# A change to a kernel

A Trainium2 kernel in Tile. Each change is traced through the code before it is run; then its result is given, and at the end why.

## The inputs

From the reference program:

~~~python
D_MODEL = 1024
BATCH = 1
SEQ = 256
DEPTH = 2
GRID_W = 64
CTX_LEN = 256
N_ADA = 9
D_FF = 2816
NORM_EPS = 1e-6
RET_HEADS = 8
RET_QK_DIM = 64
RET_V_DIM = 128
RET_CHUNK = 128
RET_ROPE_BASE = 10000.0
ATT_HEADS = 8
ATT_KV_HEADS = 2
ATT_HEAD_DIM = 64
ATT_GROUP = ATT_HEADS // ATT_KV_HEADS
WINDOW = 128
ATT_BLOCK = 128
ROPE_BASE = 10000.0
RWKV_HEADS = 8
RWKV_HEAD_DIM = 64
DECAY_LORA = 64
AAA_LORA = 64
MV_LORA = 32
GATE_LORA = 128
RWKV_GN_EPS = 64e-5
RWKV_DECAY_SCALE = 0.6065306597126334
RET_QK_W = RET_HEADS * RET_QK_DIM
RET_V_W = RET_HEADS * RET_V_DIM
ATT_Q_W = ATT_HEADS * ATT_HEAD_DIM
ATT_KV_W = ATT_KV_HEADS * ATT_HEAD_DIM
RWKV_W = RWKV_HEADS * RWKV_HEAD_DIM
RWKV_SPLITS = (RWKV_W, RWKV_W, RWKV_W, DECAY_LORA, DECAY_LORA, AAA_LORA, AAA_LORA, GATE_LORA)
RWKV_IN = sum(RWKV_SPLITS)
N_BRANCH = 3
IN_SPLITS = (RET_QK_W, RET_QK_W, RET_V_W, RET_V_W, ATT_Q_W, ATT_KV_W, ATT_KV_W, RWKV_IN, N_BRANCH * D_MODEL)
N_IN = sum(IN_SPLITS)
~~~

The reference program's inputs, by name, type and shape:

~~~text
x: float32 [1, 256, 1024]
c: float32 [1, 1024]
ctx: float32 [1, 256, 1024]
c_ctx: float32 [1024]
ada_w: float32 [2, 1024, 9216]
ada_b: float32 [2, 9216]
norm_w: float32 [2, 3, 1024]
ffn1_w_in: float32 [2, 1024, 5632]
ffn1_w_out: float32 [2, 2816, 1024]
ffn2_w_in: float32 [2, 1024, 5632]
ffn2_w_out: float32 [2, 2816, 1024]
mix_w_in: float32 [2, 1024, 8832]
ret_decay_logit: float32 [2, 2, 8]
att_q_norm: float32 [2, 64]
att_k_norm: float32 [2, 64]
att_sink: float32 [2, 8]
rwkv_shift: float32 [2, 3, 1920]
rwkv_w0: float32 [2, 2, 512]
rwkv_w_up: float32 [2, 2, 64, 512]
rwkv_a0: float32 [2, 2, 512]
rwkv_a_up: float32 [2, 2, 64, 512]
rwkv_g_up: float32 [2, 128, 512]
rwkv_k_k: float32 [2, 512]
rwkv_k_a: float32 [2, 512]
rwkv_r_k: float32 [2, 8, 64]
rwkv_v0: float32 [1, 512]
rwkv_v_down: float32 [1, 1024, 32]
rwkv_v_up: float32 [1, 32, 512]
rwkv_gn_w: float32 [2, 512]
rwkv_gn_b: float32 [2, 512]
w_branch_ret: float32 [2, 1024, 1024]
w_branch_att: float32 [2, 512, 1024]
w_branch_rwkv: float32 [2, 512, 1024]
w_out: float32 [2, 1024, 1024]
~~~

## The kernel

This version passes the check below. Parts that the changes do not touch are left out, as marked.

~~~python
import numpy as np
from contextlib import ExitStack
import concourse.bass as bass
import concourse.tile as tile
from concourse import mybir
F32 = mybir.dt.float32
F32R = mybir.dt.float32r
BF16 = mybir.dt.bfloat16
I32 = mybir.dt.int32
AF = mybir.ActivationFunctionType
ALU = mybir.AluOpType
AX = mybir.AxisListType
PSUM = bass.MemoryType.PSUM
DRAM = bass.MemoryType.DRAM
D = 1024
KT = 8
FT = 22
# ... lines 18 to 23 stand in the diff
def grp(src, n0):
    return [(src, kt, n0 + j) for kt in range(KT) for j in range(2)]
def plan_ffn(wi, wo):
    out = []
    for hf in range(2):
        for p in range(hf * HF, hf * HF + HF):
            out.append((f"g{p}", fm(wi, p)))
            out.append((f"u{p}", fm(wi, FT + p)))
# ... lines 32 to 58 stand in the diff
    for n in range(KT):
# ... lines 60 to 66 stand in the diff
    def take(s, key):
        k, b = s.plan[s.at]
        assert k == key, (k, key)
        s.at += 1
        r = list(range(s.pos, s.pos + len(b)))
# ... lines 72 to 91 stand in the diff
    pp = es.enter_context(tc.tile_pool(name="pp", bufs=1, space=PSUM))
    dp = es.enter_context(tc.tile_pool(name="dp", bufs=1, space=DRAM))
# ... lines 94 to 102 stand in the diff
        if dbg is not None and name in dbg:
            SP.dma_start(out=O[name], in_=ap)
    def const(name):
        t = mk(list(I[name].shape), "c_" + name)
        SP.dma_start(out=t, in_=I[name])
        return t
    CS = (slice(0, 256), slice(256, 512))
    def span(S):
        return slice(S[0] * 256, S[-1] * 256 + 256)
    ident = const("ident")
# ... lines 113 to 117 left out
        PE.matmul(o, w[0], h[0], start=start, stop=False)
        PE.matmul(o, w[0], h[1], start=False, stop=False)
        PE.matmul(o, w[1], h[0], start=False, stop=stop)
    def rsqrt(y, x):
        p, n = x.shape
        p0 = RS0[0]
        a = mk([128, 64], "rs_i", 2, I32)[p0:p0 + p, :n]
        b = mk([128, 64], "rs_t", 2)[p0:p0 + p, :n]
        V.tensor_scalar(a, x.bitcast(I32), 1, None, ALU.logical_shift_right)
        V.tensor_scalar(y.bitcast(I32), a, -1.0, float(0x5f3759df), ALU.mult, ALU.add)
        for _ in range(3):
            V.tensor_tensor(b, y, y, ALU.mult)
            V.scalar_tensor_tensor(b, b, -0.5, x, ALU.mult, ALU.mult)
            V.scalar_tensor_tensor(y, b, 1.5, y, ALU.add, ALU.mult)
    RS0 = [0]
    st = {}
    def split(dst, src, scale=None):
        if scale is None:
            A.copy(dst[0], src)
            V.tensor_sub(dst[1], src, dst[0].bitcast(F32))
        else:
            A.activation(dst[0], src, AF.Copy, scale=scale)
            V.scalar_tensor_tensor(dst[1], src, scale, dst[0].bitcast(F32), ALU.mult, ALU.subtract)
# ... lines 141 to 153 left out
        raw = mk([128, 1024], "m", 4)
        SP.dma_start(out=raw, in_=I["ada"][l, m * 8 + kt])
# ... lines 156 to 173 left out
    def norm(l, j, base, S, fine=None):
        tt = [q for s in S for q in (2 * s, 2 * s + 1)]
        ssq = st["ssq"]
        p1 = ps("mm")
# ... lines 178 to 184 left out
        bc = ps("mm")
        for q in tt:
            PE.matmul(bc[:, q * 128:q * 128 + 128], rs[:, q:q + 1].to_broadcast([128, 128]), ident, start=True, stop=True)
        sc = mk([128, 8, 2], "nA", 2)
# ... lines 189 to 191 left out
        H = []
# ... lines 193 to 206 left out
    def hl(h, c):
        return h[:, 0, c], h[:, 1, c]
    def dense(W, key, H, c, o):
        bl = W.take(key)
        for j, t in enumerate(bl):
            mm3(o[:, c], W.get(t), hl(H[j], c), j == 0, j == len(bl) - 1)
# ... lines 213 to 219 stand in the diff
        tasks = list(tasks)
        per = -(-len(tasks) // 20)
        for hf in range(2):
            hid = []
            for j in range(HF):
                p = hf * HF + j
                pg, pu = ps("mm"), ps("mm")
                dense(W, f"g{p}", H, c, pg)
                dense(W, f"u{p}", H, c, pu)
# ... lines 229 to 235 stand in the diff
                    t()
                tasks = tasks[per:]
            if hf == 0:
                V.tensor_scalar(gate, mods[l, base + 2], 0.5, None, ALU.mult)
            for n in range(KT):
                po = ps("mm")
# ... lines 242 to 253 left out
    def layer_consts(l, st):
        vec = mk([128, 85], "vec", 1)
        SP.dma_start(out=vec, in_=I["vec"][l])
        st["vec"] = vec
        rv = mk([128, 152], "rowv", 1)
        SP.dma_start(out=rv, in_=I["rowv"][l].partition_broadcast(128))
# ... lines 260 to 264 left out
        A.activation(u, u, AF.Exp, scale=-1.0)
# ... lines 266 to 274 left out
        lg = mk([128, 16], "lg", 1)
        V.scalar_tensor_tensor(lg, q, -2.0, u, ALU.mult, ALU.add)
        lg256 = mk([128, 16], "lg256", 1)
# ... lines 278 to 287 stand in the diff
        for g in range(4):
            SP.dma_start(out=rot[g * 32:g * 32 + 32, c], in_=q[(g ^ 1) * 32:(g ^ 1) * 32 + 32, c])
        V.tensor_tensor(q[:, c], q[:, c], st["cos"][:, c], ALU.mult)
        V.tensor_tensor(rot[:, c], rot[:, c], st["sin"][:, c], ALU.mult)
        V.tensor_tensor(q[:, c], q[:, c], rot[:, c], ALU.add)
        return q
    def ret_decay(h, st):
# ... lines 295 to 311 stand in the diff
        dense(W, f"rq{p}", H, c, o)
        q = rope_fm(o, c, st)
        o = ps("mm")
        dense(W, f"rk{p}", H, full, o)
# ... lines 316 to 318 left out
        for half in range(2):
            o = ps("mm")
# ... lines 321 to 324 left out
            ov = o.rearrange("p (a d) -> p a d", d=128)
            mu = mk([128, 4], "mu", 2)
            V.tensor_reduce(mu, ov, axis=AX.X, op=ALU.add)
            V.tensor_scalar(mu, mu, -1.0 / 1024, None, ALU.mult)
# ... lines 329 to 375 stand in the diff
        c = span(S)
        for n in range(KT):
            o = ps("mm")
            dense(W, f"bra{n}", outs[:4], c, o)
            if n % 2 == 0:
                M.append(mk([128, 2, 512], "m", 4))
            A.copy(m_view(M, n, c), o[:, c])
    def gate(W, key, H, c):
        o = ps("mm")
# ... lines 385 to 388 left out
    def ret_branch_b(W, H, outs, S, M, n):
        c = span(S)
        g = gate(W, f"gr{n}", H, c)
        o = ps("mm")
        dense(W, f"brb{n}", outs[4:], c, o)
        m = m_view(M, n, c)
        V.tensor_tensor(m, m, o[:, c], ALU.add)
        V.scalar_tensor_tensor(m, g[:, c], 1.0, m, ALU.add, ALU.mult)
    def branch(W, gk, bk, H, outs, S, M, n):
        c = span(S)
        g = gate(W, gk, H, c)
        o = ps("mm")
        dense(W, bk, outs, c, o)
        V.scalar_tensor_tensor(g[:, c], g[:, c], 1.0, o[:, c], ALU.add, ALU.mult)
# ... lines 403 to 409 stand in the diff
        rv = st["rowv"]
        V.tensor_scalar(rv[:, 24:88], rv[:, 24:88], 0.125, None, ALU.mult)
        st["sink"], st["wq"], st["wk"] = rv[:, 16:24], rv[:, 24:88], rv[:, 88:152]
        st["tab"] = []
        for j, w in enumerate((st["wq"], st["wk"])):
            tb = ph[:, 384 + j * 256:640 + j * 256].rearrange("p (x t f) -> p x t f", x=4, t=2)
            w1 = w[:, 0:32].unsqueeze(1).to_broadcast([128, 2, 32])
            w2 = w[:, 32:64].unsqueeze(1).to_broadcast([128, 2, 32])
            V.tensor_tensor(tb[:, 0], tr[:, 0], w1, ALU.mult)
            V.tensor_tensor(tb[:, 1], tr[:, 1], w2, ALU.mult)
            V.tensor_tensor(tb[:, 2], tr[:, 1], w1, ALU.mult)
            V.tensor_tensor(tb[:, 3], tr[:, 0], w2, ALU.mult)
            st["tab"].append(tb)
    def att_tok(W, H, bl, half):
        o = ps("mm")
# ... lines 425 to 429 left out
    def qk_norm(o, nh, half, j, st):
        nc_ = nh * 64
        src = o.rearrange("p (t x) -> p t x", t=2)[:, :, 0:nc_]
# ... lines 433 to 435 left out
        ss = mk([128, 2, 4], "ass", 2)
        rr = mk([128, 2, 4], "arr", 2)
# ... lines 438 to 467 left out
    def att_kv(W, H, st):
        bl = W.take("akv")
        kt_ = ps("mm")
        vt = ft()
        for half in range(2):
            o = att_tok(W, H, bl, half)
            z = qk_norm(o, 2, half, 1, st)
            for t in range(2):
                q = half * 2 + t
                PE.transpose(kt_[:, q * 128:q * 128 + 128], z[:, t * 256:t * 256 + 128], ident)
                A.copy(vt[:, q * 128:q * 128 + 128], o[:, t * 256 + 128:t * 256 + 256])
        kT = ft()
        A.copy(kT, kt_)
        st["kT"], st["v"] = kT, vt
    def att_q(W, H, grp_, S, st, outs):
        bl = W.take(f"aq{grp_}")
        c = span(S)
        qT = [ft(), ft()]
        for half in S:
            o = att_tok(W, H, bl, half)
            z = qk_norm(o, 4, half, 0, st)
            pt = ps("mm")
            for pr in range(2):
                for t in range(2):
                    PE.transpose(pt[:, pr * 256 + t * 128:pr * 256 + t * 128 + 128], z[:, t * 256 + pr * 128:t * 256 + pr * 128 + 128], ident)
            for pr in range(2):
                A.copy(qT[pr][:, CS[half]], pt[:, pr * 256:pr * 256 + 256])
        for pr in range(2):
            att_pair(2 * grp_ + pr, qT[pr], S, st, outs)
    def att_pair(pj, q, S, st, outs):
        c = span(S)
        kT, v = st["kT"], st["v"]
        po = ps("mm")
        for qt in range(c.start // 128, 4):
            qs = slice(qt * 128, qt * 128 + 128)
            n = 256 if qt < 2 else 512
            for hh in range(2):
                hb = slice(64 * hh, 64 * hh + 64)
                sk = st["sink"][:, pj * 2 + hh:pj * 2 + hh + 1]
                sc = ps("mm")
# ... lines 508 to 511 left out
                sm = mk([128, 4], "asm", 4)
# ... lines 513 to 520 left out
                pt = ps("mm")
# ... lines 522 to 528 left out
        ro = mk([128, 2, 512], "ro", 4, F32R)
# ... lines 530 to 539 left out
        V.scalar_tensor_tensor(d[:, :, 0:255], s[:, :, 1:256], w[:, 2:3], d[:, :, 0:255], ALU.mult, ALU.add)
    def rw_consts():
# ... lines 542 to 548 stand in the diff
            ub.append([mk([128, 128], f"ub{d}{b}") for b in range(2)])
            for t in ub[-1]:
# ... lines 551 to 557 stand in the diff
        hb = mk([128, 4, 8], "hvec", 1)
        V.tensor_scalar(hb[:, 0], vec[:, 45:53], 0.5, None, ALU.mult)
        V.tensor_scalar(hb[:, 1], vec[:, 53:61], 0.5, None, ALU.mult)
        V.tensor_scalar(hb[:, 2, 0:4], vec[:, 65:69], 0.5, None, ALU.mult)
# ... lines 562 to 564 left out
        lo = []
        for j, (k, c) in enumerate((("wd", full), ("ad", full), ("gd", span(S)))):
            o = ps("mm")
# ... lines 568 to 576 left out
        if l > 0:
            bl = W.take("vd")
            o = ps("mm")
# ... lines 580 to 583 left out
            vd = mk([32, 512], "vd", 1)
            A.copy(vd, o[0:32])
            st["vd"] = vd
    def rw_cols(W, H, l, p, S, st, vf):
        c = span(S)
        full = slice(0, 512)
        R = {}
        vec = st["vec"]
        lw = mk([128, 3, 128], "lora", 1)
        SP.dma_start(out=lw, in_=I["lora"][l, p])
        st["wup"], st["aup"], st["gup"] = lw[:, 0], lw[:, 1], lw[:, 2]
# ... lines 595 to 601 stand in the diff
        if l == 0:
            SP.dma_start(out=vf[p], in_=v)
        else:
            o = ps("rp")
# ... lines 606 to 617 left out
        A.activation(kk, k, AF.Copy, scale=kks)
        A.activation(sq, k, AF.Square, scale=kks)
        o = ps("rp")
        for t in range(4):
            PE.matmul(o[:, 2 * t:2 * t + 2], sq[:, t * 128:t * 128 + 128], st["bones"][:, 0:128:64], start=True, stop=True)
        ss, n = mk([128, 8], "kss", 1), mk([128, 8], "kn", 1)
# ... lines 624 to 626 left out
        nb = ps("rp")
        for t in range(4):
            for h in range(2):
                PE.matmul(nb[64 * h:64 * h + 64, t * 128:t * 128 + 128], n[:, 2 * t + h:2 * t + h + 1].to_broadcast([128, 64]), ident, start=True, stop=True)
        V.tensor_tensor(kk, kk, nb, ALU.mult)
# ... lines 632 to 638 stand in the diff
        rt = lambda: mk([128, 2, 256], "rt", 8)
        ts, ta = rt(), rt()
        for d in range(2):
            rows = slice(64 * d, 64 * d + 64)
            o = ps("rp")
            PE.matmul(o[:, 0:256], st["wup"][rows], st["tw"][rows, c], start=True, stop=True)
            PE.matmul(o[:, 256:512], st["aup"][rows], st["ad"][rows, c], start=True, stop=True)
            A.activation(ts[:, d], o[:, 0:256], AF.Tanh, scale=0.5, bias=hb[:, 0, 4 * d + p:4 * d + p + 1])
# ... lines 647 to 662 stand in the diff
            Pd = ch(P[:, d])
            if want_y:
                V.tensor_tensor(ar[:, d, :, 1], ch(r[:, c]), Pd, ALU.mult)
# ... lines 666 to 672 left out
        A.activation(kd, ta, AF.Identity, scale=hb[:, 2, p:p + 1], bias=hb[:, 2, 4 + p:5 + p])
# ... lines 674 to 678 left out
        X["pc"], X["ar"] = pc, ar
        if want_y:
            t = rt()
# ... lines 682 to 692 stand in the diff
        for q in range(4):
            PE.matmul(o[0:64, q * 128:q * 128 + 128], v[:, c.start + q * 64:c.start + q * 64 + 64], st["cm"], start=True, stop=True)
        ov = o.rearrange("p (c d) -> p c d", c=4)
        A.copy(ve[0:64, 0], ov[0:64])
        A.copy(ve[0:64, 1], ov[0:64])
        for h in range(2):
# ... lines 699 to 777 stand in the diff
        for j in range(4):
            for d in range(2):
                q = j if d == 0 else 3 - j
                U = R["U"][d]
                x = ps("rx")
# ... lines 783 to 785 left out
                rr = mk([64, 128], "rr", 2)
                A.activation(rr, x[0:64, 0:128], AF.Copy, scale=-1.0)
                for h in range(2):
                    hs = slice(64 * h, 64 * h + 64)
                    PE.matmul(x[64:128, 128 + 64 * h:192 + 64 * h], tg[0:64, d, h, q], rr[:, hs], start=True, stop=True)
                V.tensor_copy(ve[64:128, d, q], x[64:128, 128:256])
                if want_u or j < 3:
# ... lines 793 to 798 left out
                    for h in range(2):
                        hs = slice(64 * h, 64 * h + 64)
# ... lines 801 to 806 left out
                if want_y:
                    for h in range(2):
                        hs = slice(q * 128 + 64 * h, q * 128 + 64 * h + 64)
# ... lines 810 to 819 left out
    def rw_out(l, p, s, st, ya, X, out):
        c = CS[s]
        vec = st["vec"]
        y = ya[64:128].rearrange("p c (h d) -> p (c h) d", d=64)
        sqt = mk([128, 512], "rt", 8)
        sq = sqt[64:128].rearrange("p (u d) -> p u d", d=64)
        A.activation(sq, y, AF.Square)
        sst, rrt = mk([128, 8], "yss", 1), mk([128, 8], "yrr", 1)
        ss, rr = sst[64:128], rrt[64:128]
        V.tensor_reduce(ss, sq, axis=AX.X, op=ALU.add)
        V.tensor_scalar(ss, ss, 1.0 / 64, 64e-5, ALU.mult, ALU.add)
        RS0[0] = 64
        rsqrt(rr, ss)
        RS0[0] = 0
        V.tensor_tensor(sq, y, rr.unsqueeze(2).to_broadcast([64, 8, 64]), ALU.mult)
        o = ps("rp")
        for q in range(4):
            PE.transpose(o[:, q * 64:q * 64 + 64], sqt[64:128, q * 128:q * 128 + 128], ident[64:128, 64:128])
        PE.matmul(o[:, 256:512], st["gup"], st["sg"][:, c], start=True, stop=True)
        t = out[:, c]
# ... lines 840 to 879 stand in the diff
        for n in range(KT):
            branch(W, f"gw{n}", f"brw{n}", H, ros, S, M, n)
# ... lines 882 to 895 left out
            o = ps("mm")
# ... lines 897 to 902 left out
    vf = dp.tile([4, 128, 512], F32, name="vf", tag="vf")
    for l in range(2):
        S = both if l == 0 else lat
        def tasks(ll, ms):
            return [lambda m=m, kt=kt: ada_tile(ll, m, kt) for m in ms for kt in range(KT)]
        if l == 0:
# ... lines 909 to 911 left out
            H = norm(0, 0, 0, both, fine)
            tk = tasks(0, range(2, 9))
        else:
            H = norm(1, 0, 0, both)
            ada_cond()
            tk = tasks(1, range(5, 9))
        W = Weights(nc, mk, I[f"w{l}a"], plan_ffn("f1i", "f1o"))
        ffn(l, 0, W, H, both, tk)
        H = norm(l, 1, 3, both)
        if not RC:
            RC.update(rw_consts())
# ... lines 923 to 929 stand in the diff
        tk = []
        if l == 0:
            ada_cond()
            tk = tasks(1, range(5))
        W = Weights(nc, mk, I[f"w{l}c"], plan_ffn("f2i", "f2o"))
        ffn(l, 6, W, H, S, tk, last=(l == 1))
# ... lines 936 to 943 stand in the diff
    c = {"ident": np.eye(128, dtype=f)}
    hb = np.arange(128) // 64
    same = (hb[:, None] == hb[None]).astype(f)
# ... lines 947 to 949 left out
    mg = np.zeros((128, 2, 128), f)
    for d in range(2):
        before = (t[:, None] < t[None]) if d == 0 else (t[:, None] > t[None])
        incl = before | np.eye(64, dtype=bool)
        mg[0:64, d, 0:64] = before
# ... lines 955 to 969 stand in the diff
    a = np.concatenate([row.astype(f)[:, None] * i16, col.astype(f)[:, None] * i16], 1)
    tab = np.stack([np.cos(a), np.sin(a)]).reshape(2, 2, 128, 32).transpose(2, 0, 1, 3).reshape(128, 128)
    q, kk = np.arange(128)[:, None], np.arange(128)[None]
# ... lines 973 to 975 left out
def arrange(x, c, ctx, c_ctx, ada_w, ada_b, norm_w, ffn1_w_in, ffn1_w_out, ffn2_w_in, ffn2_w_out, mix_w_in,
# ... lines 977 to 987 left out
    cols = np.arange(mix_w_in.shape[2])
# ... lines 989 to 1011 left out
    I = {n: nc.dram_tensor(n, a.shape, mybir.dt.from_np(a.dtype), kind="ExternalInput").ap() for n, a in arrays.items()}
# ... lines 1013 to 1018 left out
~~~

## The check

Each version is built for the chip and then run in the instruction-level simulator with its race detector on. The run must end, and the outputs must be finite and agree with the reference within bounds. A version can fail by a data race, a semaphore race, a deadlock, NaN or inf, wrong values, a read of memory that it has not written, or a refusal by the build. The simulator fills memory that was never written with NaN and refuses most reads of bytes that still belong to an earlier tile. Tile gives a tile its slot at its first write; tiles of one tag take their slots in the order in which the code first writes them, while other ready work may be reordered; a deadlock over slots is found when the kernel is built. The race detector takes semaphore waits and drains, with what follows from them, as order. Queue order serves between TensorE's matmuls and transposes, except in the row-tile case below; on another engine it does not order a compute instruction's write after an earlier compute instruction's read, whatever the distance. It also counts as data races, when nothing orders them, two engines on one PSUM bank and 32-partition quadrant, reads included; two matmuls from different row tiles of one tiling mode into one bank and quadrant; and two Pool instructions in which different Q7 cores both read or both write the same 16 partitions, the cores being counted from each operand's start partition. A wait on an engine's compute instruction covers its earlier compute instructions. Most reads of SBUF or PSUM bytes last written under another tensor's name are refused, padding included.

## Change 1, to the kernel above

~~~diff
--- before.py
+++ after.py
@@ -18,6 +18,7 @@
 HF = 11
 EPS = 1e-6
 RCOL = 3840
+PB = 4
 DECAY = 0.6065306597126334
 def fm(src, n0, k=KT, k0=0):
     return [(src, kt, n0) for kt in range(k0, k0 + k)]
@@ -32,27 +33,35 @@
         for n in range(KT):
             out.append((f"o{hf}.{n}", fm(wo, n, HF, hf * HF)))
     return out
-RW_AT = (0, 2, 5, 6)
+ORDER = ["lo A0 P0 H0 H1 B0 A1 P1 H2 H3 ba B1 A2 P2 H4 H5 B2 A3 P3 H6 H7 kv q0 B3 bb q1 ga",
+         "lo A0 P0 H0 H1 B0 A1 P1 H2 H3 ba B1 A2 P2 H4 H5 B2 A3 P3 H6 H7 kv q0 B3 bb q1 ga"]
 def plan_mix(l):
     r0 = RCOL // 128
-    out = [("wd", fm("mix", r0 + 12)), ("ad", fm("mix", r0 + 13)), ("gd", fm("mix", r0 + 14))]
-    if l > 0:
-        out.append(("vd", [("vd", 0, 0), ("vd", 0, 1)]))
-    def rwcols(p):
-        return [(f"r{p}", fm("mix", r0 + p)), (f"k{p}", fm("mix", r0 + 4 + p)), (f"v{p}", fm("mix", r0 + 8 + p))]
-    def ret(p):
-        return [(f"rq{p}", fm("mix", p)), (f"rk{p}", fm("mix", 4 + p)), (f"rv{p}", grp("mix", 8 + 2 * p)),
-                (f"rg{2 * p}", fm("mix", 16 + 2 * p)), (f"rg{2 * p + 1}", fm("mix", 17 + 2 * p))]
-    fill = [ret(0), ret(1), [(f"bra{n}", fm("wret", n, 4, 0)) for n in range(KT)], ret(2), ret(3),
-            [e for n in range(KT) for e in ((f"gr{n}", fm("mix", 45 + n)), (f"brb{n}", fm("wret", n, 4, 4)))],
-            [("akv", grp("mix", 28)), ("aq0", grp("mix", 24)), ("aq1", grp("mix", 26))],
-            [e for n in range(KT) for e in ((f"ga{n}", fm("mix", 53 + n)), (f"bat{n}", fm("watt", n, 4)))]]
-    p = 0
-    for j, f in enumerate(fill):
-        while p < 4 and RW_AT[p] == j:
-            out += rwcols(p)
-            p += 1
-        out += f
+    out = []
+    for w in ORDER[l].split():
+        k, j = w[0], w[1:]
+        if w == "lo":
+            out += [("wd", fm("mix", r0 + 12)), ("ad", fm("mix", r0 + 13)), ("gd", fm("mix", r0 + 14))]
+            if l > 0:
+                out.append(("vd", [("vd", 0, 0), ("vd", 0, 1)]))
+        elif k == "A":
+            p = int(j)
+            out += [(f"r{p}", fm("mix", r0 + p)), (f"k{p}", fm("mix", r0 + 4 + p)), (f"v{p}", fm("mix", r0 + 8 + p))]
+        elif k == "P":
+            p = int(j)
+            out += [(f"rq{p}", fm("mix", p)), (f"rk{p}", fm("mix", 4 + p)), (f"rv{p}", grp("mix", 8 + 2 * p))]
+        elif k == "H":
+            out.append((f"rg{j}", fm("mix", 16 + int(j))))
+        elif w == "ba":
+            out += [(f"bra{n}", fm("wret", n, 4, 0)) for n in range(KT)]
+        elif w == "bb":
+            out += [e for n in range(KT) for e in ((f"gr{n}", fm("mix", 45 + n)), (f"brb{n}", fm("wret", n, 4, 4)))]
+        elif w == "kv":
+            out.append(("akv", grp("mix", 28)))
+        elif k == "q":
+            out.append((f"aq{j}", grp("mix", 24 + 2 * int(j))))
+        elif w == "ga":
+            out += [e for n in range(KT) for e in ((f"ga{n}", fm("mix", 53 + n)), (f"bat{n}", fm("watt", n, 4)))]
     for n in range(KT):
         out.append((f"gw{n}", fm("mix", 61 + n)))
         out.append((f"brw{n}", fm("wrw", n, 4)))
@@ -60,7 +69,8 @@
         out.append((f"wo{n}", fm("wout", n)))
     return out
 class Weights:
-    def __init__(s, nc, mk, ap, plan):
+    def __init__(s, nc, mk, ap, plan, pool=False):
+        s.pool = pool
         s.nc, s.mk, s.ap, s.plan = nc, mk, ap, plan
         s.n = sum(len(b) for _, b in plan)
         s.at, s.pos, s.cur = 0, 0, {}
@@ -72,20 +82,29 @@
         s.pos += len(b)
         return r
     def get(s, t, n=1):
-        p = t // 8
+        p = t // PB
         if p not in s.cur:
             nc = s.nc
-            cols = min(8, s.n - p * 8) * 128
-            raw = s.mk([128, 1024], "raw", 2)
-            nc.sync.dma_start(out=raw[:, :cols], in_=s.ap[p * 131072:p * 131072 + 128 * cols].rearrange("(p c) -> p c", p=128))
-            hi = s.mk([128, 1024], "whi", 2, F32R)
-            lo = s.mk([128, 1024], "wlo", 2, F32R)
+            cols = min(PB, s.n - p * PB) * 128
+            more = not s.pool and p % 3 > 0
+            raw = s.mk([128, PB * 128], "raw", 4)
+            o = p * PB * 16384
+            nc.sync.dma_start(out=raw[:, :cols], in_=s.ap[o:o + 128 * cols].rearrange("(p c) -> p c", p=128))
+            if more:
+                w = s.mk([128, 2, 512], "ro", 4, F32R)
+                hi, lo = w[:, 0], w[:, 1]
+            else:
+                hi = s.mk([128, PB * 128], "whi", 2, F32R)
+                lo = s.mk([128, PB * 128], "wlo", 2, F32R)
             nc.scalar.copy(hi[:, :cols], raw[:, :cols])
-            nc.vector.tensor_sub(lo[:, :cols], raw[:, :cols], hi[:, :cols].bitcast(F32))
+            if s.pool:
+                nc.gpsimd.tensor_tensor(lo[:, :cols], raw[:, :cols], hi[:, :cols].bitcast(F32), ALU.subtract)
+            else:
+                nc.vector.tensor_sub(lo[:, :cols], raw[:, :cols], hi[:, :cols].bitcast(F32))
             s.cur = {q: v for q, v in s.cur.items() if q == p - 1}
             s.cur[p] = (hi, lo)
         hi, lo = s.cur[p]
-        c = (t % 8) * 128
+        c = (t % PB) * 128
         return hi[:, c:c + 128 * n], lo[:, c:c + 128 * n]
 def body(nc, tc, I, O, es, dbg=None):
     sb = es.enter_context(tc.tile_pool(name="sb", bufs=1))
@@ -94,9 +113,9 @@
     V, A, G, PE, SP = nc.vector, nc.scalar, nc.gpsimd, nc.tensor, nc.sync
     def mk(shape, tag, bufs=1, dt=F32):
         return sb.tile(shape, dt, name=tag, tag=tag, bufs=bufs)
-    PB = {"mm": 4, "rp": 1, "rx": 2, "ry": 1}
+    NB = {"mm": 4, "rp": 1, "rx": 2, "ry": 1}
     def ps(tag):
-        return pp.tile([128, 512], F32, name="ps_" + tag, tag=tag, bufs=PB[tag])
+        return pp.tile([128, 512], F32, name="ps_" + tag, tag=tag, bufs=NB[tag])
     def ft():
         return mk([128, 512], "ft", 8)
     def dump(name, ap):
@@ -213,7 +232,7 @@
     def residual(n, o, gate, S):
         for s in S:
             V.scalar_tensor_tensor(xs[n][:, CS[s]], o[:, CS[s]], gate[:, n, s:s + 1], xs[n][:, CS[s]], ALU.mult, ALU.add)
-    HTAG = ["ar", "kA", "kbT", "gk", "tg", "ve", "at"] + ["ro"] * 4
+    HTAG = ["ar", "ar", "kbT", "kbT", "gk", "gk", "tg", "tg", "kA", "kA", "ve"]
     def ffn(l, base, W, H, S, tasks, last=False):
         c = span(S)
         gate = mk([128, 8, 2], "gate", 2)
@@ -229,7 +248,7 @@
                 sg = ft()
                 A.activation(sg[:, c], pg[:, c], AF.Silu)
                 V.tensor_tensor(sg[:, c], sg[:, c], pu[:, c], ALU.mult)
-                h = mk([128, 2, 512], HTAG[j], 4 if HTAG[j] == "ro" else 1, F32R)
+                h = mk([128, 2, 512], HTAG[j], HTAG.count(HTAG[j]), F32R)
                 split(hl(h, c), sg[:, c])
                 hid.append(h)
                 for t in tasks[:per]:
@@ -278,10 +297,9 @@
         V.tensor_scalar(lg256, lg, 256.0, None, ALU.mult)
         st["lg"], st["lg256"] = lg, lg256
     def ret_consts(st):
-        ph = mk([128, 2176], "ph", 1)
+        ph = mk([128, 1408], "ph", 1)
         SP.dma_start(out=ph, in_=I["retc"])
-        st["dpos"], st["dneg"], st["dd"] = ph[:, 0:384], ph[:, 384:768], ph[:, 768:1152]
-        st["cos"], st["sin"] = ph[:, 1152:1664], ph[:, 1664:2176]
+        st["dd"], st["cos"], st["sin"] = ph[:, 0:384], ph[:, 384:896], ph[:, 896:1408]
     def rope_fm(o, c, st):
         q, rot = ft(), ft()
         A.copy(q[:, c], o[:, c])
@@ -295,17 +313,18 @@
         lg, lg256 = st["lg"], st["lg256"]
         dt = mk([128, 2, 384], "dt", 1)
         e = ft()[:, 0:384]
-        A.activation(e, st["dpos"], AF.Copy, scale=lg[:, h:h + 1])
-        V.scalar_tensor_tensor(e, st["dneg"], lg[:, 8 + h:9 + h], e, ALU.mult, ALU.add)
+        nl = mk([128, 1], "nl", 2)
+        V.tensor_scalar(nl, lg[:, 8 + h:9 + h], -1.0, None, ALU.mult)
+        V.tensor_scalar(e, st["dd"], 0.0, lg[:, h:h + 1], ALU.max, ALU.mult)
+        V.tensor_scalar(dt[:, 1], st["dd"], 0.0, nl, ALU.min, ALU.mult)
+        V.tensor_tensor(e, e, dt[:, 1], ALU.add)
         A.activation(dt[:, 0], e, AF.Exp)
         V.tensor_tensor(dt[:, 0, 128:256], dt[:, 0, 128:256], ident, ALU.add)
-        nl = mk([128, 1], "nl", 2)
-        V.tensor_scalar(nl, lg[:, 8 + h:9 + h], -1.0, None, ALU.mult)
         A.activation(dt[:, 1], st["dd"], AF.Exp, scale=lg[:, h:h + 1], bias=lg256[:, h:h + 1])
         A.activation(e, st["dd"], AF.Exp, scale=nl, bias=lg256[:, 8 + h:9 + h])
         V.tensor_tensor(dt[:, 1], dt[:, 1], e, ALU.add)
         return dt
-    def ret_pair(W, H, p, S, st, outs):
+    def ret_proj(W, H, p, S, st):
         c = span(S)
         full = slice(0, 512)
         o = ps("mm")
@@ -329,47 +348,50 @@
             vt = ft()
             V.scalar_tensor_tensor(vt.rearrange("p (a d) -> p a d", d=128), ov, 0.125, mu.unsqueeze(2).to_broadcast([128, 4, 128]), ALU.mult, ALU.add)
             v.append(vt)
-        for j in range(2):
-            h = 2 * p + j
-            hb = slice(64 * j, 64 * j + 64)
-            dt = ret_decay(h, st)
-            po = ps("mm")
-            for i in range(4):
-                n = slice(0, 512) if (i < 2 and len(S) == 2) else CS[1]
-                sc = ps("mm")
-                PE.matmul(sc[:, n], k[hb, i * 128:i * 128 + 128], q[hb, n], start=True, stop=True)
-                sm = ft()
-                d0 = 128 - 128 * (i % 2)
-                if n.start == 0:
-                    V.tensor_tensor(sm.rearrange("p (a t) -> p a t", a=2), sc.rearrange("p (a t) -> p a t", a=2), dt[:, :, d0:d0 + 256], ALU.mult)
-                else:
-                    V.tensor_tensor(sm[:, n], sc[:, n], dt[:, 1 if i < 2 else 0, d0:d0 + 256], ALU.mult)
-                for t in range(n.start // 128, 4):
-                    ts = slice(t * 128, t * 128 + 128)
-                    PE.matmul(po[:, ts], sm[:, ts], v[i // 2][:, (i % 2) * 256 + j * 128:(i % 2) * 256 + j * 128 + 128],
-                              start=(i == 0 and ts.start == n.start), stop=(i == 3 and t == 3))
-            ss = mk([128, 4], "rss", 2)
-            t0 = c.start // 128
-            y = ft()
-            for t in range(t0, 4):
-                A.activation(y[:, t * 128:t * 128 + 128], po[:, t * 128:t * 128 + 128], AF.Square, accum_out=ss[:, t:t + 1])
-            V.tensor_scalar(ss[:, t0:], ss[:, t0:], 1.0 / 128, EPS, ALU.mult, ALU.add)
-            rr = mk([128, 4], "rrr", 2)
-            rsqrt(rr[:, t0:], ss[:, t0:])
-            V.tensor_tensor(y[:, c].rearrange("p (t d) -> p t d", d=128), po[:, c].rearrange("p (t d) -> p t d", d=128),
-                            rr[:, t0:].unsqueeze(2).to_broadcast([128, 4 - t0, 128]), ALU.mult)
-            yt = ps("mm")
-            for t in range(t0, 4):
-                PE.transpose(yt[:, t * 128:t * 128 + 128], y[:, t * 128:t * 128 + 128], ident)
-            og = ps("mm")
-            dense(W, f"rg{h}", H, c, og)
-            g = ft()
-            A.activation(g[:, c], og[:, c], AF.Tanh, scale=0.5)
-            V.scalar_tensor_tensor(g[:, c], g[:, c], 1.0, og[:, c], ALU.add, ALU.mult)
-            V.tensor_tensor(g[:, c], g[:, c], yt[:, c], ALU.mult)
-            ro = mk([128, 2, 512], "ro", 4, F32R)
-            split(hl(ro, c), g[:, c], 0.5)
-            outs.append(ro)
+        st["ret"] = q, k, v
+    def ret_head(W, H, h, S, st, outs):
+        c = span(S)
+        j = h % 2
+        q, k, v = st["ret"]
+        hb = slice(64 * j, 64 * j + 64)
+        dt = ret_decay(h, st)
+        po = ps("mm")
+        for i in range(4):
+            n = slice(0, 512) if (i < 2 and len(S) == 2) else CS[1]
+            sc = ps("mm")
+            PE.matmul(sc[:, n], k[hb, i * 128:i * 128 + 128], q[hb, n], start=True, stop=True)
+            sm = ft()
+            d0 = 128 - 128 * (i % 2)
+            if n.start == 0:
+                V.tensor_tensor(sm.rearrange("p (a t) -> p a t", a=2), sc.rearrange("p (a t) -> p a t", a=2), dt[:, :, d0:d0 + 256], ALU.mult)
+            else:
+                V.tensor_tensor(sm[:, n], sc[:, n], dt[:, 1 if i < 2 else 0, d0:d0 + 256], ALU.mult)
+            for t in range(n.start // 128, 4):
+                ts = slice(t * 128, t * 128 + 128)
+                PE.matmul(po[:, ts], sm[:, ts], v[i // 2][:, (i % 2) * 256 + j * 128:(i % 2) * 256 + j * 128 + 128],
+                          start=(i == 0 and ts.start == n.start), stop=(i == 3 and t == 3))
+        ss = mk([128, 4], "rss", 2)
+        t0 = c.start // 128
+        y = ft()
+        for t in range(t0, 4):
+            A.activation(y[:, t * 128:t * 128 + 128], po[:, t * 128:t * 128 + 128], AF.Square, accum_out=ss[:, t:t + 1])
+        V.tensor_scalar(ss[:, t0:], ss[:, t0:], 1.0 / 128, EPS, ALU.mult, ALU.add)
+        rr = mk([128, 4], "rrr", 2)
+        rsqrt(rr[:, t0:], ss[:, t0:])
+        V.tensor_tensor(y[:, c].rearrange("p (t d) -> p t d", d=128), po[:, c].rearrange("p (t d) -> p t d", d=128),
+                        rr[:, t0:].unsqueeze(2).to_broadcast([128, 4 - t0, 128]), ALU.mult)
+        yt = ps("mm")
+        for t in range(t0, 4):
+            PE.transpose(yt[:, t * 128:t * 128 + 128], y[:, t * 128:t * 128 + 128], ident)
+        og = ps("mm")
+        dense(W, f"rg{h}", H, c, og)
+        g = ft()
+        A.activation(g[:, c], og[:, c], AF.Tanh, scale=0.5)
+        V.scalar_tensor_tensor(g[:, c], g[:, c], 1.0, og[:, c], ALU.add, ALU.mult)
+        V.tensor_tensor(g[:, c], g[:, c], yt[:, c], ALU.mult)
+        ro = mk([128, 2, 512], "ro", 4, F32R)
+        split(hl(ro, c), g[:, c], 0.5)
+        outs.append(ro)
     def m_view(M, n, c):
         return M[n // 2][:, n % 2, c]
     def ret_branch_a(W, outs, S, M):
@@ -403,7 +425,7 @@
         m = m_view(M, n, c)
         V.tensor_tensor(m, m, g[:, c], ALU.add)
     def att_consts(st):
-        ph = mk([128, 2176], "ph", 1)
+        ph = mk([128, 1408], "ph", 1)
         SP.dma_start(out=ph[:, 0:384], in_=I["attc"])
         tr = ph[:, 0:128].rearrange("p (c t f) -> p c t f", c=2, t=2)
         st["amask"] = ph[:, 128:384].rearrange("p (a k) -> p a k", a=2)
@@ -542,7 +564,8 @@
         bones = const("bones")
         cm = const("cm")
         mg = const("mg")
-        rst = const("rst")
+        one = mk([128, 64], "one64")
+        V.memset(one, 1.0)
         ks = const("kscale")
         ub = []
         for d in range(2):
@@ -551,7 +574,7 @@
                 V.memset(t, 0.0)
         vbd = mk([128, 4, 128], "vbd")
         V.memset(vbd, 0.0)
-        return dict(bones=bones, cm=cm, mg=mg, rst=rst, ks=ks, ub=ub, vbd=vbd)
+        return dict(bones=bones, cm=cm, mg=mg, one=one, ks=ks, ub=ub, vbd=vbd)
     def rw_lora(W, H, l, S, st):
         full = slice(0, 512)
         vec = st["vec"]
@@ -595,7 +618,7 @@
         for j, (k, cc) in enumerate((("r", c), ("k", full), ("v", full))):
             o = ps("mm")
             dense(W, f"{k}{p}", H, cc, o)
-            t = mk([128, 512], "rkv", 3)
+            t = mk([128, 512], "rr_" + k, {"r": 2, "k": 1, "v": 2}[k])
             conv(o, 4 * j + p, cc, st, t)
             R[k] = t
         r, k, v = R["r"], R["k"], R["v"]
@@ -632,7 +655,7 @@
         R["kk"] = kk
         R["U"] = [None, None]
         return R
-    def rw_prep(l, p, s, R, st, want_y, X):
+    def rw_prep(l, p, s, R, st, want_y, X, off, ad_):
         c = CS[s]
         hb = st["hb"]
         r, k, v, kk = R["r"], R["k"], R["v"], R["kk"]
@@ -647,16 +670,19 @@
             A.activation(ta[:, d], o[:, 256:512], AF.Tanh, scale=0.5, bias=hb[:, 1, 4 * d + p:4 * d + p + 1])
         V.tensor_scalar(ts, ts, 0.5, 0.5, ALU.mult, ALU.add)
         L = rt()
-        V.tensor_tensor_scan(L[:, 0], st["rst"], ts[:, 0], 0.0, ALU.mult, ALU.add)
-        V.tensor_tensor_scan(L[:, 1, ::-1], st["rst"], ts[:, 1, ::-1], 0.0, ALU.mult, ALU.add)
+        for q in range(4):
+            e = q * 64 + 63
+            V.tensor_tensor_scan(L[:, 0, e - 63:e + 1], st["one"], ts[:, 0, e - 63:e + 1], 0.0, ALU.mult, ALU.add)
+            rev = slice(e, e - 64 if q else None, -1)
+            V.tensor_tensor_scan(L[:, 1, rev], st["one"], ts[:, 1, rev], 0.0, ALU.mult, ALU.add)
         P, iP = rt(), rt()
         A.activation(P, L, AF.Exp, scale=-DECAY)
         A.activation(iP, L, AF.Exp, scale=DECAY)
         pc = mk([128, 2, 4], "pc", 2)
         G.tensor_copy(pc[:, 0], P[:, 0, 63::64])
         G.tensor_copy(pc[:, 1], P[:, 1, 0::64])
-        ar = mk([128, 2, 4, 2, 64], "ar", 1)
-        kb = mk([128, 2, 4, 2, 64], "kA", 1)
+        ar = mk([128, 2, 4, 2, 64], "ar", 2)
+        kb = mk([128, 2, 4, 2, 64], "kA", 2)
         ch = lambda t: t.rearrange("p (c t) -> p c t", t=64)
         kkc = ch(kk[:, c])
         for d in range(2):
@@ -682,11 +708,90 @@
             V.tensor_tensor(t[:, 0], kd[:, 0], kd[:, 1], ALU.add)
             V.tensor_tensor(t[:, 0], t[:, 0], r[:, c], ALU.mult)
             V.tensor_scalar(t[:, 0], t[:, 0], st["vec"][:, 69 + p:70 + p], None, ALU.mult)
+        kbT = mk([128, 2, 4, 128], "kbT", 2)
+        for d in range(2):
             o = ps("rp")
-            PE.matmul(o[:, 0:256], st["bones"], t[:, 0], start=True, stop=True)
-            bv = mk([128, 256], "bv", 1)
-            V.tensor_tensor(bv, o[:, 0:256], v[:, c], ALU.mult)
-            X["bv"] = bv
+            for q in range(4):
+                PE.transpose(o[:, q * 128:q * 128 + 128], kb[:, d, q].rearrange("p a t -> p (a t)"), ident)
+            A.activation(kbT[:, d].rearrange("p c x -> p (c x)"), o, AF.Copy, scale=st["ks"])
+        X["kbT"] = kbT
+        gk = mk([128, 2, 4, 128], "gk", 2)
+        tg = mk([128, 2, 2, 4, 64], "tg", 2)
+        mg = st["mg"]
+        dg, dr = mk([64, 2, 8, 32], "rt", 8), mk([64, 8, 32], "rt", 8)
+        for d in (1, 0):
+            for h in range(2):
+                hs = slice(64 * h, 64 * h + 64)
+                u = slice(4 * h, 4 * h + 4)
+                o = ps("rx")
+                ov = o.rearrange("p (c x) -> p c x", c=4)
+                n = 128 if want_y else 64
+                for q in range(4):
+                    PE.matmul(ov[:, q, 0:n], kb[hs, d, q].rearrange("p a t -> p (a t)"), ar[hs, d, q].rearrange("p a t -> p (a t)")[:, 0:n], start=True, stop=True)
+                for b in range(2):
+                    bs = slice(32 * b, 32 * b + 32)
+                    A.activation((dr if d else dg[:, 0])[bs, u], ov[64 + 32 * b:96 + 32 * b, :, bs], AF.Copy, scale=-0.5)
+                A.activation(off[32 * d:32 * d + 32, s, u], ov[64 + 32 * d:96 + 32 * d, :, 32 - 32 * d:64 - 32 * d], AF.Copy, scale=-0.5)
+                V.tensor_tensor(gk[hs, d, :, 0:n], ov[0:64, :, 0:n], mg[0:64, d, 0:n].unsqueeze(1).to_broadcast([64, 4, n]), ALU.mult)
+                if want_y:
+                    V.tensor_tensor(tg[64:128, d, h], ov[64:128, :, 64:128], mg[64:128, d, 64:128].unsqueeze(1).to_broadcast([64, 4, 64]), ALU.mult)
+            if d:
+                V.transpose(dg[:, 1].rearrange("p u t -> p (u t)"), dr.rearrange("p u t -> p (u t)"))
+        X["gk"], X["tg"] = gk, tg
+        for b in range(2):
+            SP.dma_start(out=ad_[b, s].rearrange("d u r t -> r (d u) t"), in_=dg[32 * b:32 * b + 32].rearrange("p d u t -> p (d u) t"))
+        X["t"] = t if want_y else None
+    def rw_inverse(ad_):
+        acc = mk([128, 32, 32], "kA", 2)
+        for g in range(2):
+            SP.dma_start(out=acc[g * 64:g * 64 + 64], in_=ad_.rearrange("b s d u r t -> (b s d u) r t"))
+        tt = mk([128, 16, 32], "tt", 1)
+        SP.dma_start(out=tt, in_=I["i0"])
+        tm = mk([128, 16, 16], "tm", 1)
+        for j in range(31):
+            n, m = 31 - j, j // 2 + 1
+            t = tm.rearrange("p a b -> p (a b)")[:, 0:m * n].rearrange("p (a b) -> p a b", a=m)
+            G.tensor_tensor(t, acc[:, j, j + 1:32].unsqueeze(1).to_broadcast([128, m, n]), tt[:, 0:m, j:j + 1].to_broadcast([128, m, n]), ALU.mult)
+            G.tensor_tensor(tt[:, 0:m, j + 1:32], tt[:, 0:m, j + 1:32], t, ALU.add)
+        td = dp.tile([64, 16, 2, 32], F32, name="td", tag="td", bufs=2)
+        for g in range(2):
+            SP.dma_start(out=td[:, :, g], in_=tt[g * 64:g * 64 + 64])
+        return td
+    def rw_merge(X, off, td):
+        z = mk([64, 2, 2, 8, 32], "kA", 2)
+        for b in range(2):
+            SP.dma_start(out=z[32 * b:32 * b + 32].rearrange("p s d u t -> p (s d u) t"), in_=td[32 * b:32 * b + 32].rearrange("u j g i -> (j g) u i"))
+        tn, xm = mk([64, 2, 8, 32], "rt", 8), mk([64, 2, 8, 32], "rt", 8)
+        fl = lambda t: t.rearrange("p s u t -> p (s u t)")
+        uu = lambda t: t.rearrange("p h c t -> p (h c) t")
+        V.transpose(tn[0:32].rearrange("p s u t -> p s (u t)"), z[0:32, :, 0].rearrange("p s u t -> p s (u t)"))
+        for s in range(2):
+            tg = X[s]["tg"]
+            for b in range(2):
+                bs = slice(32 * b, 32 * b + 32)
+                A.copy(uu(tg[bs, 0])[:, :, bs], z[bs, s, 0])
+                V.transpose(uu(tg[bs, 1])[:, :, bs], z[bs, s, 1])
+                os_ = slice(32 - 32 * b, 64 - 32 * b)
+                G.memset(uu(tg[os_, b])[:, :, bs], 0.0)
+        o, o2 = ps("rx"), ps("rx")
+        ov = o.rearrange("p (s u x) -> p s u x", s=2, x=32)
+        o2v = o2.rearrange("p (s u x) -> p s u x", s=2, x=32)
+        ab = (slice(0, 32), slice(32, 64))
+        for d in range(2):
+            a, b = ab[d], ab[1 - d]
+            for s in range(2):
+                for u in range(8):
+                    PE.matmul(ov[b, s, u], off[a, s, u], tn[a, s, u] if d == 0 else z[a, s, 1, u], start=True, stop=True)
+            (A.copy if d else V.tensor_copy)(xm[b], ov[b])
+        for d in range(2):
+            a, b = ab[d], ab[1 - d]
+            for s in range(2):
+                for u in range(8):
+                    PE.matmul(o2v[a, s, u], xm[b, s, u], uu(X[s]["tg"][b, d])[:, u, b], start=True, stop=True)
+                (A.copy if d else V.tensor_copy)(uu(X[s]["tg"][a, d])[:, :, b], o2v[a, s])
+    def rw_vals(s, R, st, want_y, X):
+        c = CS[s]
+        v = R["v"]
         ve = mk([128, 2, 4, 128], "ve", 1)
         vb = st["vbd"]
         o = ps("rp")
@@ -699,79 +804,15 @@
             hs = slice(64 * h, 64 * h + 64)
             V.tensor_copy(vb[hs, :, hs], ov[0:64, :, hs])
         X["ve"], X["vb"] = ve, vb
-        kbT = mk([128, 2, 4, 128], "kbT", 1)
-        for d in range(2):
+        if want_y:
             o = ps("rp")
-            for q in range(4):
-                PE.transpose(o[:, q * 128:q * 128 + 128], kb[:, d, q].rearrange("p a t -> p (a t)"), ident)
-            A.activation(kbT[:, d].rearrange("p c x -> p (c x)"), o, AF.Copy, scale=st["ks"])
-        X["kbT"] = kbT
-        gk = mk([128, 2, 4, 128], "gk", 1)
-        tg = mk([128, 2, 2, 4, 64], "tg", 1)
-        at = mk([64, 2, 2, 4, 64], "at", 1)
-        mg = st["mg"]
-        for d in range(2):
-            for h in range(2):
-                hs = slice(64 * h, 64 * h + 64)
-                o = ps("rx")
-                ov = o.rearrange("p (c x) -> p c x", c=4)
-                n = 128 if want_y else 64
-                for q in range(4):
-                    PE.matmul(ov[:, q, 0:n], kb[hs, d, q].rearrange("p a t -> p (a t)"), ar[hs, d, q].rearrange("p a t -> p (a t)")[:, 0:n], start=True, stop=True)
-                V.tensor_tensor(gk[hs, d, :, 0:n], ov[0:64, :, 0:n], mg[0:64, d, 0:n].unsqueeze(1).to_broadcast([64, 4, n]), ALU.mult)
-                if want_y:
-                    V.tensor_tensor(tg[64:128, d, h], ov[64:128, :, 64:128], mg[64:128, d, 64:128].unsqueeze(1).to_broadcast([64, 4, 64]), ALU.mult)
-                A.activation(at[:, d, h], ov[64:128, :, 0:64], AF.Copy, scale=-0.5)
-        X["gk"], X["tg"] = gk, tg
-        atb = mk([64, 512], "rt", 8)
-        V.transpose(atb, at[:, 1].rearrange("p h c t -> p (h c t)"))
-        ad_ = dp.tile([64, 2, 512], F32, name="ad_", tag="ad_", bufs=2)
-        SP.dma_start(out=ad_[:, 0], in_=at[:, 0].rearrange("p h c t -> p (h c t)"))
-        SP.dma_start(out=ad_[:, 1], in_=atb)
-        acc = mk([128, 32, 32], "kA", 1)
-        av = ad_.rearrange("s d (u t) -> s (d u) t", t=64)
-        for b in range(2):
-            for g in range(4):
-                src = av[b * 32:b * 32 + 32, :, b * 32:b * 32 + 32].rearrange("s c t -> c s t")
-                SP.dma_start(out=acc[b * 64 + g * 16:b * 64 + g * 16 + 16], in_=src)
-        V.memset(acc.rearrange("p s t -> p (s t)")[:, 0:1024:33], 1.0)
-        tt = mk([128, 8, 32], "tt", 1)
-        SP.dma_start(out=tt, in_=I["i0"])
-        tm = mk([128, 8, 32], "tm", 1)
-        for i in range(1, 32):
-            V.tensor_tensor(tm[:, :, 0:i + 1], tt[:, :, 0:i + 1], acc[:, 0:i + 1, i].unsqueeze(1).to_broadcast([128, 8, i + 1]), ALU.mult)
-            V.tensor_reduce(tt[:, :, i], tm[:, :, 0:i + 1], axis=AX.X, op=ALU.add)
-        td = dp.tile([2, 4, 16, 8, 32], F32, name="td", tag="td", bufs=2)
-        SP.dma_start(out=td.rearrange("b g c j i -> (b g c) j i"), in_=tt)
-        tn = mk([64, 2, 2, 4, 64], "kA", 1)
-        V.memset(tn, 0.0)
-        V.memset(tg[0:64, 0], 0.0)
-        for b in range(2):
-            for d in range(2):
-                dst = (tg if d == 0 else tn)[b * 32:b * 32 + 32, d].rearrange("p h c t -> p (h c) t")[:, :, b * 32:b * 32 + 32]
-                for g in range(4):
-                    SP.dma_start(out=dst[g * 8:g * 8 + 8], in_=td[b, g, d * 8:d * 8 + 8].rearrange("c j i -> j c i"))
-        fl = lambda t: t.rearrange("p h c t -> p (h c t)")
-        V.transpose(fl(tn[:, 0]), fl(tg[0:64, 0]))
-        V.transpose(fl(tg[0:64, 1]), fl(tn[:, 1]))
-        o, o2 = ps("rx"), ps("rx")
-        xm = mk([64, 2, 2, 4, 32], "xm", 1)
-        for d in range(2):
-            a, b = (slice(0, 32), slice(32, 64)) if d == 0 else (slice(32, 64), slice(0, 32))
-            ov = o.rearrange("p (u x) -> p u x", x=32)
-            o2v = o2.rearrange("p (u x) -> p u x", x=32)
-            for h in range(2):
-                for q in range(4):
-                    PE.matmul(ov[b, h * 4 + q], at[a, d, h, q, b], tn[a, d, h, q, a], start=True, stop=True)
-            A.copy(xm[b, d].rearrange("p h c x -> p (h c) x"), ov[b, 0:8])
-            for h in range(2):
-                for q in range(4):
-                    PE.matmul(o2v[a, h * 4 + q], xm[b, d, h, q], tg[b, d, h, q, b], start=True, stop=True)
-            A.copy(tg[a, d].rearrange("p h c t -> p (h c) t")[:, :, b], o2v[a, 0:8])
-        return X
+            PE.matmul(o[:, 0:256], st["bones"], X["t"][:, 0], start=True, stop=True)
+            bv = mk([128, 256], "bv", 1)
+            V.tensor_tensor(bv, o[:, 0:256], v[:, c], ALU.mult)
+            X["bv"] = bv
     def rw_chain(l, p, s, R, st, want_y, want_u, X):
         pc, ar, ve, vb, kbT, gk, tg = (X[n] for n in ("pc", "ar", "ve", "vb", "kbT", "gk", "tg"))
-        ya = mk([128, 4, 128], "ya", 1) if want_y else None
+        ya = mk([128, 4, 128], "rt", 8) if want_y else None
         seen = set()
         yp = ps("ry") if want_y else None
         n = 128 if want_y else 64
@@ -840,40 +881,62 @@
         A.activation(t, o[:, 0:256], AF.Identity, scale=vec[:, 73 + p:74 + p], bias=vec[:, 77 + p:78 + p])
         V.tensor_tensor(t, t, X["bv"], ALU.add)
         V.tensor_tensor(t, t, o[:, 256:512], ALU.mult)
-    def rw_pair(W, H, l, p, S, st, vf, outs):
+    def rw_front(W, H, l, p, S, st, vf):
         R = rw_cols(W, H, l, p, S, st, vf)
-        out = mk([128, 512], "rwo", 4)
-        outs.append(out)
+        X = [{}, {}]
+        off = mk([64, 2, 8, 32], "off", 1)
+        ad_ = dp.tile([2, 2, 2, 8, 32, 32], F32, name="ad_", tag="ad_", bufs=2)
         for s in range(2):
-            want_y = s in S
-            X = {}
-            rw_prep(l, p, s, R, st, want_y, X)
-            ya = rw_chain(l, p, s, R, st, want_y, s == 0, X)
-            if want_y:
-                rw_out(l, p, s, st, ya, X, out)
+            rw_prep(l, p, s, R, st, s in S, X[s], off, ad_)
+        st["rw"] = R, X, off, rw_inverse(ad_)
+    def rw_back(l, p, S, st):
+        R, X, off, td = st["rw"]
+        rw_merge(X, off, td)
+        for s in range(2):
+            rw_vals(s, R, st, s in S, X[s])
+            ya = rw_chain(l, p, s, R, st, s in S, s == 0, X[s])
+            if s in S:
+                rw_out(l, p, s, st, ya, X[s], R["r"])
+        c = span(S)
+        SP.dma_start(out=st["od"][p, :, c], in_=R["r"][:, c])
     RC = {}
     def mix(l, W, H, S, vf):
         c = span(S)
         st = dict(RC)
         st["ui"] = [0, 0]
         layer_consts(l, st)
-        rw_lora(W, H, l, S, st)
-        ret_consts(st)
-        M, ret_o, att_o, rw_o = [], [], [], []
-        fill = [lambda: ret_pair(W, H, 0, S, st, ret_o), lambda: ret_pair(W, H, 1, S, st, ret_o),
-                lambda: ret_branch_a(W, ret_o, S, M),
-                lambda: ret_pair(W, H, 2, S, st, ret_o), lambda: ret_pair(W, H, 3, S, st, ret_o),
-                lambda: [ret_branch_b(W, H, ret_o, S, M, n) for n in range(KT)],
-                lambda: (att_consts(st), att_kv(W, H, st), att_q(W, H, 0, S, st, att_o), att_q(W, H, 1, S, st, att_o)),
-                lambda: [branch(W, f"ga{n}", f"bat{n}", H, att_o, S, M, n) for n in range(KT)]]
-        p = 0
-        for j, f in enumerate(fill):
-            while p < 4 and RW_AT[p] == j:
-                rw_pair(W, H, l, p, S, st, vf, rw_o)
-                p += 1
-            f()
+        M, ret_o, att_o = [], [], []
+        st["od"] = dp.tile([4, 128, 512], F32, name="od", tag="od", bufs=2)
+        for w in ORDER[l].split():
+            k, j = w[0], w[1:]
+            if w == "lo":
+                rw_lora(W, H, l, S, st)
+                ret_consts(st)
+            elif k == "A":
+                rw_front(W, H, l, int(j), S, st, vf)
+            elif k == "B":
+                rw_back(l, int(j), S, st)
+            elif k == "P":
+                ret_proj(W, H, int(j), S, st)
+            elif k == "H":
+                ret_head(W, H, int(j), S, st, ret_o)
+            elif w == "ba":
+                ret_branch_a(W, ret_o, S, M)
+            elif w == "bb":
+                for n in range(KT):
+                    ret_branch_b(W, H, ret_o, S, M, n)
+            elif w == "kv":
+                att_consts(st)
+                att_kv(W, H, st)
+            elif k == "q":
+                att_q(W, H, int(j), S, st, att_o)
+            elif w == "ga":
+                for n in range(KT):
+                    branch(W, f"ga{n}", f"bat{n}", H, att_o, S, M, n)
         ros = []
-        for t in rw_o:
+        for p in range(4):
+            t = mk([128, 512], "rt", 8)
+            SP.dma_start(out=t[:, c], in_=st["od"][p, :, c])
             ro = mk([128, 2, 512], "ro", 4, F32R)
             split(hl(ro, c), t[:, c])
             ros.append(ro)
@@ -923,7 +986,7 @@
         xd = dp.tile([8, 128, 512], F32, name="xd", tag="xd", bufs=2)
         for kt in range(KT):
             SP.dma_start(out=xd[kt], in_=xs[kt])
-        W = Weights(nc, mk, I[f"w{l}b"], plan_mix(l))
+        W = Weights(nc, mk, I[f"w{l}b"], plan_mix(l), True)
         ms = mix(l, W, H, S, vf)
         mix_out(l, W, ms, S, xd)
         H = norm(l, 2, 6, S)
@@ -936,8 +999,8 @@
 def pack(plan, mats):
     blocks = [mats[s][k * 128:k * 128 + 128, n * 128:n * 128 + 128] for _, bl in plan for s, k, n in bl]
     out = []
-    for j in range(0, len(blocks), 8):
-        out.append(np.concatenate(blocks[j:j + 8], axis=1).reshape(-1))
+    for j in range(0, len(blocks), PB):
+        out.append(np.concatenate(blocks[j:j + PB], axis=1).reshape(-1))
     return np.concatenate(out)
 def shape_consts():
     f = np.float32
@@ -955,15 +1018,14 @@
         mg[0:64, d, 64:] = incl
         mg[64:, d, 64:] = incl * f(0.5)
     c["mg"] = mg
-    c["rst"] = np.broadcast_to((np.arange(256) % 64 != 0).astype(f), (128, 256)).copy()
-    g = (np.arange(128) % 64) // 16
-    c["i0"] = (np.arange(32)[None, None] == (g[:, None] * 8 + np.arange(8)[None])[:, :, None]).astype(f)
+    g = np.arange(128) // 64
+    c["i0"] = (np.arange(32)[None, None] == (g[:, None] + 2 * np.arange(16)[None])[:, :, None]).astype(f)
     c["kscale"] = np.where(np.arange(128) < 64, 1.0, 0.5).astype(f)[:, None]
     dd = (np.arange(384)[None] - 128 - np.arange(128)[:, None]).astype(f)
     inv = np.power(f(10000.0), -(np.arange(32, dtype=f) / f(32)))
     ang = np.arange(512, dtype=f)[None] * inv[:, None]
     cos, sin = np.cos(ang), np.sin(ang)
-    c["retc"] = np.concatenate([np.maximum(dd, 0), np.maximum(-dd, 0), dd, np.tile(cos, (4, 1)),
+    c["retc"] = np.concatenate([dd, np.tile(cos, (4, 1)),
                                 np.concatenate([-sin, sin, -sin, sin], 0)], 1).astype(f)
     i16 = np.power(f(10000.0), -(np.arange(16, dtype=f) / f(16)))
     row, col = np.repeat(np.arange(4), 64), np.arange(256) % 64
~~~

### Trace

1. The diff in order.
- `PB = 4`: weight packs go from 8 blocks to 4; `pack`, `cols` and offsets follow, and the PSUM table becomes `NB`.
- `ORDER` and `plan_mix`: front, back, projection, head, attention and branch steps are interleaved.
- `Weights`: `raw` 4 slots, `whi`/`wlo` halved, FFN packs also in `ro`, mix packs subtracted on Pool.
- `HTAG`, `ph` 1408 wide, `ret_decay` from `dd` alone, `ret_pair` split.
- `one64` scans; `rr_r`/`rr_k`/`rr_v`; `ar`, `kA`, `kbT`, `gk`, `tg` get 2 slots.
- `rw_prep`, `rw_inverse` (Pool), `rw_merge` and `rw_vals` are separated; outputs go through `od`; `i0` and `retc` change.

2. Packs. Offset `p * PB * 16384` is 65536p, and `pack` concatenates 4 blocks as [128,512]. A `grp` spans 16 blocks, so 4 packs. The second half asks again for the first pack; `if p not in s.cur` reloads it. `vd` adds 2 blocks, so groups start even and a two-block `get` stays inside a pack. Values hold.

3. Is `ret_decay` the same function? e = max(dd,0)·lg, plus min(dd,0)·(-lg8), which equals max(-dd,0)·lg8. `dt[:, 1]` is written, read, then overwritten under Tile's tracking. `att_consts` needs 896 columns of `ph`, within 1408.

4. Scans. q=0: `slice(63, None, -1)` gives 63..0; q=3: e=255, `slice(255, 191, -1)` gives 255..192. Each starts at 0.0 with factor one, matching the old reset.

5. Inverse. `acc` partition is (b s d u), twice over for g. Row of `tt` is g+2j by the new `i0`. At j=0, m=1, n=31; j=14, m=8, n=17, 136 elements; j=30, m=16, n=1. `tm` has 256. Rows beyond m are zero at column j, so the truncation loses nothing. `td` [u,j,g,i] read as `(j g) u i` restores row 2j+g. The recurrence equals the old one.

6. Merge. d=0 takes `off[0:32]` (rows 0..31, columns 32..63) and `tn[0:32]`; d=1 takes `off[32:64]` and `z[32:64, s, 1]`, which are the old blocks. Outputs of different row tiles land in different quadrants: d=0 row tile 0 writes 32:64, d=1 row tile 32 writes 0:32. `o2` mirrors that. The zero blocks are (rows 32:64, columns 0:32) for d=0 and the reverse for d=1: correct. No unwritten byte of `tn`, `xm` or `off` is read.

7. Slots. `kA` runs kb0, kb1, acc, z; each kb is last read in its own prep. `ar`, `kbT`, `gk`, `tg` hold s=0 and s=1 until B, and A(p+1) follows B(p). `rt` keeps two `t` tiles to `rw_vals`, leaving six slots for prep. `R["r"]` is overwritten only after prep has read it.

8. Does `ro` deadlock? H4..H7 fill its 4 slots until `bb`, yet `q0` allocates two more `ro` tiles before `bb`. Their first writes must wait for `brb`. Meanwhile two `po` tiles hold two of four `mm` banks, leaving two for `gate` and `branch`-style products. No later `ro` tile is first written by `bb`, so `bb` is other ready work and can overtake. B3 uses `rp`, `rx`, `ry`. The inner lines of `att_pair` are left out; the printed ones show no cycle.

9. Space per partition: `ar`, `kA`, `kbT`, `gk`, `tg` +20 KiB, `rr_*` +4, `off` +2, `tt` +1; weights -8, `rwo` -8, `at` -4, `ph` -3, `xm` -2, `ya` -2, `rst` -1, `one64` +0.25. The net is about -0.75 KiB.

10. New Pool work. Weight splitting is now `nc.gpsimd.tensor_tensor(lo...)` over partitions 0..127: core 2 writes 32..47 and core 3 writes 48..63. The inverse's operations use the same mapping. `rw_merge` adds `G.memset(uu(tg[os_, b])[:, :, bs], 0.0)`. With b=0, `os_` is 32:64. Counted from the operand's start partition, core 0 writes 32..47 and core 1 writes 48..63. So different cores write the same 16 partitions as in any full-height Pool instruction.

11. Is there a wait between them? The bytes belong to `tg` and `lo`, so no shared bytes join them. After B0's memsets, the next Pool work is the weight pack for A1. It waits on its `raw` DMA, the ACT copy of `hi`, and PE reads of an older `wlo` slot. Those PE reads can precede the merge, since two slots allow a pack ahead. None of these waits covers the memset's completion. On the other side, the memset's data dependencies are only on accesses to `tg`; if that reaches `z`, it covers the inverse of this pair, but by itself not later packs for P0, H0, H1 or prefetched ones.

12. Does Pool queue order close it? The Trainium skill says consecutive Pool instructions are no barrier between Q7 cores: a core begins N+1 when its own share of N is done, and where N+1 reads what a different core wrote in N it asks for a wait on the producer's completion semaphore. Core 0 can therefore write 32..47 for the memset while core 2 still writes there for a subtract. The check counts this by partitions and includes read against read, so distinct bytes are no defence. The s=1 memset repeats it, and so do all four pairs in both layers. The b=1 memset starts at 0 and matches the usual mapping.

13. Other new accesses: `V.transpose` with [32,8,32] operands moves 32x32 blocks, though the Trainium skill does not give its operand rank rules. `od` is a tracked DRAM tile.

14. Weighing: arithmetic, layouts and slots hold as printed. The `ro` order is a lesser risk of deadlock at build. The Pool memset starting at partition 32, beside Pool subtracts starting at 0 with no shared tile, is the fault expected first, unless Tile adds a wait that no printed line shows. The forecast is a data race.

Verdict before the run: it fails with a data race (chance of passing: 40 in 100).

### Result

The version passed the check.

## Why change 1 passed

A near version was refused by the build:

~~~text
ValueError: I-3303: Engine Pool is invalid for TensorScalarPtr instruction. Must be DVE. A scalar_tensor_tensor runs only on the Vector engine (DVE), and the compiler refuses the program. Use nc.vector.scalar_tensor_tensor
  line 911, in mix: rw_lora(W, H, l, S, st)
  line 591, in rw_lora: dense(W, k, H, c, o)
  line 231, in dense: mm3(o[:, c], W.get(t), hl(H[j], c), j == 0, j == len(bl) - 1)
  line 101, in get: nc.gpsimd.scalar_tensor_tensor(lo[:, :cols], raw[:, :cols], 1.0, hi[:, :cols].bitcast(F32), ALU.mult, ALU.subtract)
~~~

From that version to this one (the hunks that bear on the fault; 8 others are left out):

~~~diff
--- before.py
+++ after.py
@@ -99,5 +99,5 @@
             nc.scalar.copy(hi[:, :cols], raw[:, :cols])
             if s.pool:
-                nc.gpsimd.scalar_tensor_tensor(lo[:, :cols], raw[:, :cols], 1.0, hi[:, :cols].bitcast(F32), ALU.mult, ALU.subtract)
+                nc.gpsimd.tensor_tensor(lo[:, :cols], raw[:, :cols], hi[:, :cols].bitcast(F32), ALU.subtract)
             else:
                 nc.vector.tensor_sub(lo[:, :cols], raw[:, :cols], hi[:, :cols].bitcast(F32))
~~~

The line that decides between the two versions is `nc.gpsimd.tensor_tensor(lo[:, :cols], raw[:, :cols], hi[:, :cols].bitcast(F32), ALU.subtract)`. The near version issued `nc.gpsimd.scalar_tensor_tensor(...)` there and was refused at the first `W.get` reached from `rw_lora`. Its rule comes from the message: that instruction runs only on the Vector engine. `tensor_tensor` is one the Trainium skill does describe on GPSIMD, and `raw`, `hi` and `lo` are SBUF tiles, so the ban on PSUM for that engine is respected. Multiplying by 1.0 changed no value.

The riskiest new pair is `G.memset(uu(tg[os_, b])[:, :, bs], 0.0)` at start partition 32 against full-height Pool work. Cores 0 and 1 write partitions that cores 2 and 3 write elsewhere. The run reported no race, so it found the pairs ordered. From the inverse, a chain runs from `tt` by DMA to `td`, to `z`, then `A.copy(uu(tg[bs, 0])...)`, but the memset writes other bytes of `tg` than that copy, so the overlap of bytes gives it no wait on that `tg` access. Afterwards, chain matmuls read the zeroed blocks of `tg`, and later splits wait for ACT copies of `hi` and for PE reads of their `wlo` slots, which may come after those matmuls. No run isolates either chain, and the pass does not settle the chip.

The trace in hindsight. Step 11 went wrong: "None of these waits covers the memset's completion." It is right that `tg` and `lo` share no bytes, but it counted only the waits that the data need, and Tile may add a wait that no printed line shows. The printed `td`, `z` and `tg` lines give a path from the inverse to the copies into `tg`, but the memset writes other bytes of `tg`. In `ret_head`, the `Tanh` of `og` waits for matmuls that consumed Pool-split weights, but ACT's later `tg` copy writes other bytes than the memset, so it does not carry that to the memset. Step 14 then treated an unproved gap as the leading fault. Which of these waits Tile emitted is not shown.

Step 12's core overlap and the hazard it names are real; only the missing order was unproved. Step 10 accepted the Pool subtract without checking its instruction's engine, the one point the near version failed. Step 2's 4 packs to a `grp` hold in layer 0 only: in layer 1 `vd` shifts each group by two blocks, so a `grp` touches 5 packs, which changes no value. Step 8's risk, `ro` held by H4 to H7 while `q0` wants two more, did not deadlock: `bb` can run first and frees them. Step 9's total of -0.75 KiB recounts correctly.

To carry over. When elementwise work moves to Pool, check that the exact instruction is allowed there. Where Pool operands start at different partitions, follow waits through DMA, ACT and PE in both directions before calling the pair unordered.
